# A change to a kernel

A Trainium2 kernel in Tile. Each change is traced through the code before it is run; then its result is given, and at the end why.

## The inputs

From the reference program:

~~~python
D_MODEL = 1024
BATCH = 1
SEQ = 512
DEPTH = 2
GRID_W = 64
CTX_LEN = 256
CHUNK = 64
GLA_HEADS = 4
GLA_DK = 64
GLA_DV = 128
GLA_GATE_RANK = 16
GLA_GATE_TAU = 16.0
ATT_Q_HEADS = 8
ATT_KV_HEADS = 2
ATT_HEAD_DIM = 64
ATT_GROUP = ATT_Q_HEADS // ATT_KV_HEADS
ROPE_AXIS_DIM = ATT_HEAD_DIM // 2
ROPE_THETA = 10000.0
Q_BLOCK = 128
HGRN_HEADS = 8
HGRN_DF = 128
HGRN_DV = D_MODEL // HGRN_HEADS
D_FF = ((8 * D_MODEL + 3 * 256 - 1) // (3 * 256)) * 256
EVEN_SIZES = (GLA_HEADS * GLA_DK, GLA_HEADS * GLA_DK, GLA_HEADS * GLA_DV, GLA_HEADS * GLA_DV, 2 * GLA_GATE_RANK,
              ATT_Q_HEADS * ATT_HEAD_DIM, ATT_KV_HEADS * ATT_HEAD_DIM, ATT_KV_HEADS * ATT_HEAD_DIM)
ODD_SIZES = (HGRN_HEADS * HGRN_DF,) * 3 + (HGRN_HEADS * HGRN_DV,) * 2
EVEN_MIX = GLA_HEADS * GLA_DV + ATT_Q_HEADS * ATT_HEAD_DIM
ODD_MIX = HGRN_HEADS * HGRN_DV
kernel_name = 'hybrid_gla_gqa_hgrn2_prefix_dit'
_drawn_inputs = setup_inputs
def setup_inputs(seed: int = 0) -> dict:
    key = jax.random.key(seed)
    ks = iter(jax.random.split(key, 32))
    n_even, n_odd = (DEPTH + 1) // 2, DEPTH // 2
    D = D_MODEL
    def nrm(shape, scale):
        return scale * jax.random.normal(next(ks), shape, jnp.float32)
    def gain(shape):
        return 1.0 + nrm(shape, 0.02)
    return {
        'x': nrm((BATCH, SEQ, D), 1.0),
        'c': nrm((BATCH, D), 1.0),
        'ctx': nrm((BATCH, CTX_LEN, D), 1.0),
        'c_ctx': nrm((D,), 1.0),
        'mod_w': nrm((DEPTH, D, 6 * D), D ** -0.5),
        'mod_b': nrm((DEPTH, 6 * D), 0.02),
        'norm_pre_mix': gain((DEPTH, D)),
        'norm_post_mix': gain((DEPTH, D)),
        'norm_pre_ffn': gain((DEPTH, D)),
        'norm_post_ffn': gain((DEPTH, D)),
        'even_w_in': nrm((n_even, D, sum(EVEN_SIZES)), D ** -0.5),
        'gla_w_gate': nrm((n_even, 2, GLA_GATE_RANK, GLA_HEADS * GLA_DK), GLA_GATE_RANK ** -0.5),
        'gla_b_gate': nrm((n_even, 2, GLA_HEADS * GLA_DK), 0.02),
        'gla_out_norm': gain((n_even, GLA_DV)),
        'att_q_norm': gain((n_even, ATT_HEAD_DIM)),
        'att_k_norm': gain((n_even, ATT_HEAD_DIM)),
        'even_w_out': nrm((n_even, EVEN_MIX, D), EVEN_MIX ** -0.5),
        'odd_w_in': nrm((n_odd, D, sum(ODD_SIZES)), D ** -0.5),
        'hgrn_lower_bounds': nrm((2, DEPTH, HGRN_HEADS * HGRN_DF), 0.1),
        'hgrn_out_norm': gain((n_odd, HGRN_DV)),
        'odd_w_out': nrm((n_odd, ODD_MIX, D), ODD_MIX ** -0.5),
        'ffn_w_gate': nrm((DEPTH, D, D_FF), D ** -0.5),
        'ffn_w_up': nrm((DEPTH, D, D_FF), D ** -0.5),
        'ffn_w_down': nrm((DEPTH, D_FF, D), D_FF ** -0.5),
    }
def setup_inputs(seed=0):
    import zlib
    import numpy as np
    out = dict(_drawn_inputs(seed))
    spreads = {}
    factors = {'norm_post_mix': 3.838,
     'norm_pre_ffn': 3.491,
     'norm_post_ffn': 12.474,
     'gla_b_gate': 8.0,
     'gla_out_norm': 5.807,
     'att_q_norm': 8.0,
     'att_k_norm': 8.0,
     'hgrn_lower_bounds': 32.142,
     'hgrn_out_norm': 200.0}
    for name, (base, spread) in spreads.items():
        noise = np.random.default_rng([zlib.crc32(name.encode()), seed]).standard_normal(out[name].shape)
        drawn = base * np.exp(spread * noise) if base else spread * noise
        out[name] = jnp.asarray(drawn.astype(out[name].dtype))
    for name, factor in factors.items():
        out[name] = (out[name] * factor).astype(out[name].dtype)
    return out
~~~

## The kernel

This version passes the check below. Parts that the changes do not touch are left out, as marked.

~~~python
from contextlib import ExitStack
import concourse.bass as bass
import concourse.tile as tile
from concourse import mybir
from concourse._compat import with_exitstack
from concourse.masks import make_identity
F32 = mybir.dt.float32
F32R = mybir.dt.float32r
BF16 = mybir.dt.bfloat16
U8 = mybir.dt.uint8
AF = mybir.ActivationFunctionType
ALU = mybir.AluOpType
AX = mybir.AxisListType
PSUM = bass.MemoryType.PSUM
P = 128
D = 1024
KD = D // P
SEQ = 512
CTX = 256
NT = SEQ + CTX
NTT = NT // P
LT = SEQ // P
# ... lines 23 to 25 left out
WU = 1024
R_C, R_CC, R_NPM, R_MB, R_NQM, R_NPF, R_NQF, R_BG, R_LB, R_GG, R_HG, R_END = 0, 8, 16, 32, 128, 144, 160, 176, 180, 212, 213, 214
class Split:
    def __init__(self, net, latpool):
        self.net, self.latpool, self.tiles = net, latpool, {}
# ... lines 31 to 40 left out
class Net:
# ... lines 42 to 46 left out
        self.cst = pool("cst")
        self.wp = pool("wp")
        self.hc = pool("hc")
        self.sm = pool("sm", 4)
        self.ps = pool("ps", space=PSUM)
        self.dr = pool("dr", space=bass.MemoryType.DRAM)
    def pool(self, name, bufs=1):
        return self.tc.tile_pool(name=name, bufs=bufs, reuse_waits="tile")
# ... lines 55 to 58 left out
    def sc_tile(self, name, which=None):
        if which is None:
            self.turn = which = 1 - self.turn
        return self.ps.tile([P, 512], F32, tag=f"sc{which}", bufs=1, name=name)
    def tr_tile(self, name):
        return self.ps.tile([P, 512], F32, tag="tr", bufs=2, name=name)
# ... lines 65 to 67 left out
    def constants(self):
        nc, I, cst = self.nc, self.I, self.cst
        self.ident = cst.tile([P, P], F32, name="ident")
# ... lines 71 to 73 left out
        self.one = cst.tile([P, 1], F32, name="one")
        nc.gpsimd.memset(self.one, 1.0)
        self.col = cst.tile([P, R_END], F32, name="col")
        self.modb = self.col[:, R_MB : R_MB + 96]
        self.col_rows(
            "rows", 0, P, (
                (R_C, I["c"].rearrange("o (k p) -> (o k) p", p=P), 8),
                (R_CC, I["c_ctx"].rearrange("(k p) -> k p", p=P), 8),
                (R_NPM, I["norm_pre_mix"].rearrange("l (k p) -> (l k) p", p=P), 16),
                (R_MB, I["mod_b"].rearrange("l (k p) -> (l k) p", p=P), 96),
            )
        )
        self.scT = cst.tile([P, KD, 32], F32, name="scT")
        nc.gpsimd.memset(self.scT, 0.0)
        nc.scalar.activation(
            self.scT[:, :, 0:2].rearrange("p k r -> p r k"),
# ... lines 90 to 96 stand in the diff
            self.nc.scalar.dma_start(out=rows[at - r0 : at - r0 + n, :], in_=src)
        pt = self.tr_tile(f"pt_{nm}")
        self.nc.tensor.transpose(pt[:, 0 : r1 - r0], rows, self.ident[0 : r1 - r0, 0 : r1 - r0])
        self.nc.vector.tensor_copy(self.col[:, r0:r1], pt[:, 0 : r1 - r0])
    def late_constants(self):
        nc, I, cst = self.nc, self.I, self.cst
        self.col_rows(
            "rows2", R_NQM, R_END, (
                (R_NQM, I["norm_post_mix"].rearrange("l (k p) -> (l k) p", p=P), 16),
                (R_NPF, I["norm_pre_ffn"].rearrange("l (k p) -> (l k) p", p=P), 16),
                (R_NQF, I["norm_post_ffn"].rearrange("l (k p) -> (l k) p", p=P), 16),
                (R_BG, I["gla_b_gate"].rearrange("o d (k p) -> (o d k) p", p=P), 4),
                (R_LB, I["hgrn_lower_bounds"].rearrange("d l (k p) -> (d l k) p", p=P), 32),
                (R_GG, I["gla_out_norm"], 1),
                (R_HG, I["hgrn_out_norm"], 1),
# ... lines 112 to 118 stand in the diff
        nc, cst = self.nc, self.cst
        a0 = self.col[:, R_LB : R_LB + 32].rearrange("p (d l k) -> p d l k", d=2, l=2)
        mx = cst.tile([P, 2, 8], F32, name="lb_mx")
        nc.vector.tensor_tensor(mx, a0[:, :, 0, :], a0[:, :, 1, :], op=ALU.max)
        e = cst.tile([P, 2, 2, 8], F32, name="lb_e")
        for l in range(2):
            nc.vector.tensor_tensor(e[:, :, l, :], a0[:, :, l, :], mx, op=ALU.subtract)
        nc.scalar.activation(e, e, AF.Exp)
        s = cst.tile([P, 2, 8], F32, name="lb_s")
        nc.vector.tensor_tensor(s, e[:, :, 0, :], e[:, :, 1, :], op=ALU.add)
        nc.vector.reciprocal(s, s)
        for l in range(2):
            nc.vector.tensor_tensor(e[:, :, l, :], e[:, :, l, :], s, op=ALU.mult)
        self.lb = cst.tile([P, 2, 8], F32, name="lb")
        nc.vector.tensor_tensor(s, e[:, :, 0, :], e[:, :, 1, :], op=ALU.add)
        nc.vector.tensor_tensor(self.lb, s, e[:, :, 0, :], op=ALU.subtract)
        self.lb1 = cst.tile([P, 2, 8], F32, name="lb1")
# ... lines 136 to 148 stand in the diff
            for j in range(4):
                nc.tensor.matmul(
                    acc[32 * j : 32 * j + 32, :],
                    self.scT[:, k, :],
                    u[j // 2][:, (j % 2) * 512 : (j % 2) * 512 + 512],
                    start=(k == 0),
                    stop=(k == KD - 1),
                    tile_position=(0, 32 * j),
                )
        rows = self.wp.tile([P, WU], F32, tag="mraw", bufs=2, name=f"modrows{l}{g}")[:, :512]
        nc.vector.tensor_copy(rows, acc)
        pt = self.tr_tile(f"modT{l}{g}")
        for b in range(4):
            nc.tensor.transpose(pt[:, b * P : (b + 1) * P], rows[:, b * P : (b + 1) * P], self.ident)
        mc = self.cst.tile([P, 2, 16], F32, name=f"modcol{l}{g}")
        v = pt.rearrange("p (b j s) -> p j b s", b=4, j=4)
        bias = self.modb[:, l * 48 + 16 * g : l * 48 + 16 * g + 16].rearrange("p (j b) -> p j b", j=4)
# ... lines 166 to 171 stand in the diff
        a = self.cst.tile([P, 2, 8], F32, name=f"aff{l}{m_scale}")
        gain = self.col[:, row + 8 * l : row + 8 * l + 8]
        self.nc.vector.scalar_tensor_tensor(
# ... lines 175 to 193 stand in the diff
        ms = self.sm.tile([P, w], F32, tag=f"ms{w}", name="ms")
        nc.vector.tensor_scalar(ms, ss, 1.0 / n, EPS, op0=ALU.mult, op1=ALU.add)
        rs = self.sm.tile([P, w], F32, tag=f"rs{w}", name="rs")
        nc.gpsimd.tensor_tensor(rs, ms, self.neghalf.to_broadcast([P, w]), op=ALU.pow)
        return rs
    def sumsq(self, pool, src):
        junk = pool.tile([P, D], BF16, tag="junk", bufs=1, name="junk")
        ss = self.sm.tile([P, 1], F32, tag="ss", name="ss")
        self.nc.scalar.activation(junk, src, AF.Square, accum_out=ss)
        return ss
    def pre_norm(self, pool, t, xt, A, B, h):
        nc = self.nc
        r = 0 if t < LT else 1
        rs = self.rstd(self.sumsq(pool, xt), D)
        xn = pool.tile([P, D], F32, tag="xn", bufs=2, name=f"xn{t}")
        nc.vector.tensor_scalar(xn, xt, rs, None, op0=ALU.mult)
        tok = slice(t * P, (t + 1) * P)
        for hf in range(2):
            pt = self.tr_tile(f"hT{t}{hf}")
            f = pool.tile([P, 4, P], F32, tag="hf", bufs=2, name=f"hf{t}{hf}")
# ... lines 214 to 225 left out
    def put(self, h, k, tok, f):
        H, L = h.hl(k, tok)
        self.nc.scalar.copy(H, f)
        self.nc.vector.tensor_tensor(L, f, H.bitcast(F32), op=ALU.subtract)
    def post_norm(self, pool, y, x, gv):
        nc = self.nc
        rs = self.rstd(self.sumsq(pool, y), D)
        tmp = pool.tile([P, D], F32, tag="xn", bufs=2, name="pn")
        nc.vector.scalar_tensor_tensor(tmp, y, rs, gv, op0=ALU.mult, op1=ALU.mult)
# ... lines 235 to 246 left out
    def unit_cols(self, w, c0, n=P):
# ... lines 248 to 253 left out
    def gemm_T(self, pt, W, h, groups, o=0):
        for t0, n in groups:
# ... lines 256 to 263 left out
    def nat_units(self, w, c0, n, half):
        src = w[half * 512 : half * 512 + 512, c0 : c0 + n].rearrange("(k p) m -> p k m", p=P)
        if 4 * n <= WU:
            return [self.unit(src, 4, n)]
        return [self.unit(src[:, 2 * q : 2 * q + 2, :], 2, n) for q in range(2)]
    def gemm_nat(self, w, c0, n, h, tiles, evac, psum=None, us=None):
        us = us or self.nat_units(w, c0, n, 0) + self.nat_units(w, c0, n, 1)
        kp = KD // len(us)
        for t0 in tiles:
            pt = (psum or self.mm_tile)("nat").rearrange("p (a b) -> p a b", a=2)
            for a in range(2):
                tok = slice((t0 + a) * P, (t0 + a + 1) * P)
                for k in range(KD):
                    W = us[k // kp]
                    self.mm3(
                        pt[:, a, :n],
                        h.hl(k, tok),
                        (W[0][:, k % kp, :], W[1][:, k % kp, :]),
                        k == 0,
                        k == KD - 1,
                    )
            evac(t0, pt)
    def acc_part(self, units, act, tiles, ys, first, end=None):
        nc = self.nc
        n = len(units)
        for t in tiles:
            pt = self.mm_tile("acc")
            tok = slice(t * P, (t + 1) * P)
            for hf in range(2):
                cs = slice(hf * 512, hf * 512 + 512)
# ... lines 294 to 309 left out
    def scan(self, pool, nm, arr, q, ksum, dscale, f, nt, hpp, V, Sf0, Sb0, final, o_evac):
        nc = self.nc
        N = nt * P
# ... lines 313 to 317 left out
        def rowt(hh):
            return kd * hh if hpp > 1 else 0
        CT = pool.tile([P, ns, 32], F32, tag="CT", bufs=2, name=f"CT{nm}")
        def compact(lhs, rhs, m):
            for hh in range(hpp):
                pc = self.sc_tile(f"pc{nm}")
                pv = pc[:, : nt * 32].rearrange("p (s i) -> p s i", s=nt)
                for t in range(nt):
                    for j in range(4):
                        cs = slice(t * P + 32 * j, t * P + 32 * j + 32)
                        nc.tensor.matmul(
# ... lines 329 to 333 left out
                            tile_position=(rowt(hh), 32 * j),
# ... lines 335 to 342 left out
        while b < P:
# ... lines 344 to 353 left out
            nb = N // (2 * b)
            tv = f[:, :, : 2 * nb].rearrange("p a (n h) -> p a n h", h=2)
            for lo, ohalf, thalf in ((0, 0, 1), (2, 1, 0)):
                dst = blk[:, lo : lo + 2, :, ohalf, :]
                tb = tv[:, :, :, thalf]
                if lo == 2:
                    tb = tb[:, ::-1, :]
                tb = tb[:, :, :, None].to_broadcast([P, 2, nb, b])
# ... lines 362 to 364 left out
        tot = f
        ST = pool.tile([P, ns, P], F32, tag="qk" if hpp > 1 else "ST", bufs=4 if hpp > 1 else 1, name=f"ST{nm}")
        groups = [(hh, t0, min(4, nt - t0)) for hh in range(hpp) for t0 in range(0, nt, 4)]
        for hh, t0, n in groups:
            pb = self.sc_tile(f"pb{nm}").rearrange("p (s i) -> p s i", s=4)
            K64, Q64 = qks[64][rowp(hh), 0, :], qks[64][rowp(hh), 1, :]
# ... lines 371 to 387 stand in the diff
            nc.vector.tensor_copy(ST[ps_, :, 32 * j : 32 * j + 32], CT[ps_, :, :])
        states = [{}, {}]
        ends = []
        for d, S0, a in ((0, Sf0, 0), (1, Sb0, 2)):
            order = list(range(nt)) if d == 0 else list(range(nt))[::-1]
            steps = order if final else order[:-1]
            order = order + [None]
            kn = pool.tile([P, len(steps), P], F32, tag="kn", bufs=1 if hpp > 1 else 2, name=f"kn{nm}{d}")
            prev = S0
            if prev is not None:
                states[d][order[0]] = prev
            pt = self.tr_tile(f"knp{nm}{d}")
            for i, t in enumerate(steps):
                nc.tensor.transpose(pt[:, i * P : (i + 1) * P], arr[:, a, t * P : (t + 1) * P], self.ident)
            nc.scalar.copy(kn, pt[:, : len(steps) * P].rearrange("p (s i) -> p s i", s=len(steps)))
            pd = self.sc_tile(f"pd{nm}{d}").rearrange("p (s v) -> p s v", s=4)
            for i, t in enumerate(steps):
# ... lines 405 to 408 left out
            for i, t in enumerate(steps):
# ... lines 410 to 415 left out
                states[d][order[i + 1]] = S
            ends.append(prev)
        for hh, t0, n in groups:
            po = self.tr_tile(f"po{nm}").rearrange("p (s v) -> p s v", s=4)
            for t in range(t0, t0 + n):
                terms = [(ST[:, hh * nt + t, :], V(t, hh))]
                for d, a in ((0, 3), (1, 1)):
                    S = states[d].get(t)
                    if S is not None:
                        terms.append((arr[rowp(hh), a, t * P : (t + 1) * P], S[rowp(hh), :]))
                for i, (l, r) in enumerate(terms):
                    nc.tensor.matmul(po[:, t - t0, :], l, r, start=(i == 0), stop=(i == len(terms) - 1))
            o_evac(hh, t0, n, po[:, :n, :])
        return ends
    def even_mixer(self, h, mix, zu, last):
        nc, I = self.nc, self.I
        w = I["even_w_in"][0]
# ... lines 433 to 438 stand in the diff
            return natq.rearrange("p t (m n e) -> p t m n e", m=4, n=2)[:, :, :, n, :]
        mg = self.pool("mixg")
        mixg = mg.__enter__()
        tp = self.open_pool("gate")
        zn = tp.tile([P, NTT, 32], F32, name="zn")
        zT = tp.tile([32, NT], F32, name="zT")
        def ev_z(t0, pt):
            nc.scalar.copy(zn[:, t0 : t0 + 2, :], pt[:, :, 0:32])
            nc.scalar.copy(q_part(0)[:, t0 : t0 + 2], pt[:, :, 32:288].rearrange("p t (m e) -> p t m e", m=4))
        with self.tc.issue_after(last):
            self.gemm_nat(w, 1536, 288, h, tiles, ev_z, us=zu)
# ... lines 450 to 453 left out
        for g in range(0, NTT, 4):
            pt = self.tr_tile("zTp")
            n = min(4, NTT - g)
            for i in range(n):
                nc.tensor.transpose(pt[0:32, i * P : (i + 1) * P], zn[:, g + i, :], self.ident)
            nc.vector.tensor_copy(zT[:, g * P : (g + n) * P], pt[0:32, : n * P])
# ... lines 460 to 475 stand in the diff
                else:
                    nc.scalar.copy(t, pt[:, :NT])
                    gk[c] = t
            def ev_v(t0, pt, c0=256 * c):
                nc.scalar.copy(gv[:, t0 : t0 + 2, c0 : c0 + 256], pt[:, :, :256])
# ... lines 481 to 526 stand in the diff
                nc.tensor.matmul(pt, wg[:, d, c * P : (c + 1) * P], zT[:, t0 : t0 + N], start=True, stop=True)
                am = tp.tile([P, 2, SEQ], F32, tag="am", bufs=2, name="am")
                a, m = am[:, 0, :N], am[:, 1, :N]
                nc.scalar.activation(a, pt, AF.Abs, bias=bias)
                nc.scalar.activation(a, a, AF.Exp, scale=-1.0)
                nc.scalar.activation(a, a, AF.Ln, bias=self.one)
                nc.vector.tensor_scalar(m, pt, bias, 0.0, op0=ALU.add, op1=ALU.min)
                nc.vector.tensor_tensor(m, m, a, op=ALU.subtract)
                nc.scalar.activation(f[:, d, :], m, AF.Exp, scale=1.0 / 16.0)
            fs.append(f)
        return fs
    def gla_job(self, gp, c, t0, nt, f, gq, gk, gv, states):
        nc = self.nc
        N = nt * P
        tok = slice(t0 * P, t0 * P + N)
        nm = f"g{c}{t0}"
# ... lines 543 to 548 left out
        def V(t, hh):
            return gv[:, t0 + t, (2 * c + hh) * P : (2 * c + hh + 1) * P]
        def evac(hh, t, n, po):
            nc.scalar.copy(gv[:, t0 + t : t0 + t + n, (2 * c + hh) * P : (2 * c + hh + 1) * P], po)
        s0 = states or (None, None)
        return self.scan(gp, nm, arr, q, k, 2.0, f, nt, 2, V, s0[0], s0[1], t0 >= LT, evac)
    def gated_T(self, pool, src, nh, grow, cat, groups):
        nc = self.nc
        gain = self.col[:, grow : grow + 1]
        for hh in range(nh):
            for t0, n in groups:
                pt = self.tr_tile("catT")
                for i in range(n):
                    nc.tensor.transpose(pt[:, i * P : (i + 1) * P], src(t0 + i, hh), self.ident)
                tok = slice(t0 * P, (t0 + n) * P)
# ... lines 564 to 600 stand in the diff
        kH = ap.tile([P, NT], F32R, tag="kH", name="kH")
        kL = ap.tile([P, NT], F32R, tag="kL", name="kL")
        for t in (4, 5, 0, 1, 2, 3):
            tok = slice(t * P, (t + 1) * P)
            pt = self.tr_tile("qT")
            for m in range(4):
                nc.tensor.transpose(pt[:, m * P : (m + 1) * P], natq[:, t, m * P : (m + 1) * P], self.ident)
            pv = pt.rearrange("p (m i) -> p m i", m=4)
            nc.scalar.copy(qH[:, :, tok], pv)
# ... lines 610 to 617 stand in the diff
            rp = slice(64 * n, 64 * n + 64)
            tok = slice(t * P, (t + 1) * P)
            k0, kn = (0, NT) if t < LT else (SEQ, CTX)
            s = self.mm_tile("S")
            for c0 in range(k0, k0 + kn, 512):
                cn = min(512, k0 + kn - c0)
                self.mm3(
                    s[:, c0 - k0 : c0 - k0 + cn],
                    (qH[rp, m, tok], qL[rp, m, tok]),
                    (kH[rp, c0 : c0 + cn], kL[rp, c0 : c0 + cn]),
                    True,
# ... lines 629 to 644 stand in the diff
                pt = self.tr_tile("pT")
                for i in range(pn):
                    nc.tensor.transpose(pt[:, i * P : (i + 1) * P], p[:, (g + i) * P : (g + i + 1) * P], self.ident)
                dst = pT[:, g : g + pn, :]
                src = pt[:, : pn * P].rearrange("p (c i) -> p c i", c=pn)
                if g == 0:
                    nc.scalar.copy(dst, src)
                else:
                    nc.vector.tensor_copy(dst, src)
            return pT
        for j in range(4):
            for t0, n in ((4, 2), (0, 4)):
                kt = range(NTT) if t0 < LT else range(LT, NTT)
                po = self.sc_tile("attO", 0)
                for i in range(n):
                    pTs = [probs(2 * j + a, t0 + i) for a in range(2)]
                    for ci, c in enumerate(kt):
                        for a in range(2):
                            vs = 128 + 64 * (j // 2)
                            nc.tensor.matmul(
                                po[64 * a : 64 * a + 64, i * P : (i + 1) * P],
                                natk[:, c, vs : vs + 64],
                                pTs[a][:, ci, :],
                                start=(ci == 0),
                                stop=(ci == len(kt) - 1),
                                tile_position=(0, 64 * a),
# ... lines 671 to 677 stand in the diff
        fi = mix.tile([P, NTT, D], F32, name="fio")
        for c0 in range(0, D, 256):
            def ev(t0, pt, c0=c0):
                nc.scalar.copy(fi[:, t0 : t0 + 2, c0 : c0 + 256], pt[:, :, :256])
            self.gemm_nat(w, 3 * D + c0, 256, h, (4, 0, 2), ev)
        with self.pool("hg") as gp:
            ones = gp.tile([P, CTX], F32, tag="ones", name="ones")
            nc.gpsimd.memset(ones, 1.0)
            for hd in range(8):
                f = gp.tile([P, 2, SEQ], F32, tag="f", bufs=2, name=f"f{hd}")
                arr = gp.tile([P, 4, SEQ], F32, tag="arr", bufs=2, name=f"arr{hd}")
                ks = gp.tile([P, SEQ], F32, tag="ks", bufs=1, name=f"ks{hd}")
                S0 = []
                for d in range(2):
                    pt = self.mm_tile(f"ff{hd}{d}")
                    self.gemm_T(pt, self.unit_cols(w, (1 + d) * D + hd * P), h, ((512, 256), (0, 512)))
# ... lines 694 to 714 left out
                    pk = self.tr_tile("kcT")
                    for i in range(2):
                        nc.tensor.transpose(pk[:, i * P : (i + 1) * P], kc[:, i * P : (i + 1) * P], self.ident)
                    kn = gp.tile([P, CTX], F32, tag="kcn", bufs=2, name="kcn")
# ... lines 719 to 737 left out
                def evac(hh, t0, n, po, hd=hd):
                    o = fi[:, 0:LT, hd * P : (hd + 1) * P]
                    nc.scalar.copy(o, po)
                    sq = gp.tile([P, LT, P], F32, tag="sq", bufs=1, name="sq")
                    nc.vector.tensor_tensor(sq, o, o, op=ALU.mult)
                    ss = self.sm.tile([P, LT], F32, tag="ss4", name="ss4")
                    nc.vector.tensor_reduce(ss, sq, axis=AX.X, op=ALU.add)
                    rs = self.rstd(ss, P, LT)
                    nc.vector.tensor_tensor(o, o, rs[:, :, None].to_broadcast([P, LT, P]), op=ALU.mult)
                self.scan(gp, f"h{hd}", arr, q, ks, 1.0, f, LT, 1, V, S0[0], S0[1], False, evac)
        with self.pool("ro") as rp:
            for c0 in range(0, D, 256):
                def eo(t0, pt, c0=c0):
                    s = rp.tile([P, 2, 256], F32, tag="sq", bufs=2, name="silu")
                    nc.scalar.activation(s, pt[:, :, :256], AF.Silu)
                    o = fi[:, t0 : t0 + 2, c0 : c0 + 256]
                    nc.vector.tensor_tensor(o, o, s, op=ALU.mult)
                self.gemm_nat(w, 4 * D + c0, 256, h, (0, 2), eo)
            cat = Split(self, h.latpool)
            self.gated_T(rp, lambda t, hh: fi[:, t, hh * P : (hh + 1) * P], 8, R_HG, cat, ((0, 4),))
        return cat
    def post_pre(self, pp, y, t, gvs, xsrc, xdst, nxt):
        nc = self.nc
        xt = pp.tile([P, D], F32, tag="xt", bufs=2, name=f"xr{t}")
        nc.sync.dma_start(out=xt, in_=xsrc(t))
        self.post_norm(pp, y, xt, gvs[0 if t < LT else 1])
        if xdst is not None:
            nc.sync.dma_start(out=xdst(t), in_=xt)
        if nxt is not None:
            A, B, h = nxt
            self.pre_norm(pp, t, xt, A, B, h)
    def out_proj(self, wop, pp, w, cat, tiles, end):
        units = [self.rows_unit(w, c) if c < 4 else self.rows_unit(w, c, wop) for c in range(KD)]
        for t0 in range(0, len(tiles), 2):
# ... lines 772 to 788 left out
    def ffn(self, fp, yp, l, h, tiles, early, end, extra=()):
# ... lines 790 to 794 left out
        parts = [2] * 9 + [4]
# ... lines 796 to 835 left out
        c0 = 0
# ... lines 837 to 846 left out
    def run(self):
        nc, I, out = self.nc, self.I, self.out
        self.constants()
        x1 = self.dr.tile([NT, D], F32, name="x1")
        x2 = self.dr.tile([NT, D], F32, name="x2")
        def xin(t):
            return I["x"][0, t * P : (t + 1) * P, :] if t < LT else I["ctx"][0, (t - LT) * P : (t - LT + 1) * P, :]
        def xat(x):
            return lambda t: x[t * P : (t + 1) * P, :]
        order = (4, 5, 0, 1, 2, 3)
        lat = (0, 1, 2, 3)
        ha = self.open_pool("ha", "right")
        h = Split(self, ha)
        with self.pool("pre0") as pp:
            xT = pp.tile([P, KD, NT], F32, name="xT")
            for t in order:
                xt = pp.tile([P, D], F32, tag="xt", bufs=6, name=f"xt{t}")
                nc.sync.dma_start(out=xt, in_=xin(t))
                rs = self.rstd(self.sumsq(pp, xt), D)
# ... lines 866 to 878 left out
            for half in range(2):
                ks = slice(4 * half, 4 * half + 4)
                acc = self.sc_tile(f"mod_acc00{half}")[:, :256]
                for k in range(KD):
                    u = pp.tile([P, 2, 512], F32, tag="mraw", bufs=9, name=f"mraw00{half}{k}")
# ... lines 884 to 889 left out
                    for j in range(4):
                        nc.tensor.matmul(
# ... lines 892 to 896 left out
                            tile_position=(0, 32 * j),
# ... lines 898 to 904 left out
                for m in range(2):
                    c0 = 8 * m + 4 * half
                    bias = self.modb[:, c0 : c0 + 4].rearrange("p (j b) -> p j b", j=2)
                    for r in range(2):
                        nc.vector.tensor_tensor(
                            mc[:, r, c0 : c0 + 4].rearrange("p (j b) -> p j b", j=2), v[:, m, :, :, r], bias, op=ALU.add
                        )
                gain = self.col[:, R_NPM + 4 * half : R_NPM + 4 * half + 4]
                nc.vector.scalar_tensor_tensor(
                    A[:, :, ks], self.mod_m(0, 1)[:, :, ks], 1.0, gain[:, None, :].to_broadcast([P, 2, 4]), op0=ALU.add, op1=ALU.mult
                )
                if half == 0:
                    zu += self.nat_units(I["even_w_in"][0], 1536, 288, 0)
                for r, tok in ((1, slice(512, 768)), (0, slice(0, 512))):
                    for k in range(ks.start, ks.stop):
                        x = xT[:, k, tok]
                        if r == 0 and k % 4:
                            nc.scalar.activation(x, x, AF.Identity, bias=B[:, r, k : k + 1], scale=A[:, r, k : k + 1])
                        else:
                            nc.vector.tensor_scalar(x, x, A[:, r, k : k + 1], B[:, r, k : k + 1], op0=ALU.mult, op1=ALU.add)
# ... lines 925 to 940 stand in the diff
        with self.pool("mix0") as mix:
# ... lines 942 to 963 stand in the diff
def tile_hybrid_backbone(ctx: ExitStack, tc: tile.TileContext, I, out, dbg=None):
    Net(ctx, tc, I, out, dbg).run()
_INS = [
    "x", "c", "ctx", "c_ctx", "mod_w", "mod_b", "norm_pre_mix", "norm_post_mix", "norm_pre_ffn", "norm_post_ffn",
    "even_w_in", "gla_w_gate", "gla_b_gate", "gla_out_norm", "att_q_norm", "att_k_norm", "even_w_out",
    "odd_w_in", "hgrn_lower_bounds", "hgrn_out_norm", "odd_w_out", "ffn_w_gate", "ffn_w_up", "ffn_w_down",
]
def constant_arrays():
# ... lines 972 to 976 left out
    tok = np.arange(SEQ)
    inv = np.float32(10000.0) ** (-np.arange(0, 32, 2, dtype=np.float32) / np.float32(32))
    row, col = (tok // 64).astype(np.float32), (tok % 64).astype(np.float32)
    ang = np.concatenate([row[:, None] * inv, col[:, None] * inv], axis=-1).astype(np.float32)
    cs = np.stack([np.cos(ang), np.sin(ang)], axis=1).astype(np.float32)
    rope = np.ascontiguousarray(cs.reshape(LT, P, 2, 32).transpose(1, 0, 2, 3))
    return {"const_masks": masks, "const_rope": rope}
def kernel(**inputs):
# ... lines 985 to 991 left out
    for n, a in src.items():
        a = np.ascontiguousarray(a)
        arrays[f"in_{n}_dram"] = a
        I[n] = nc.dram_tensor(f"in_{n}_dram", a.shape, mybir.dt.from_np(a.dtype), kind="ExternalInput").ap()
# ... lines 996 to 1000 left out
~~~

## The check

Each version is built for the chip and then run in the instruction-level simulator with its race detector on. The run must end, and the outputs must be finite and agree with the reference within bounds. A version can fail by a data race, a semaphore race, a deadlock, NaN or inf, wrong values, a read of memory that it has not written, or a refusal by the build. The simulator fills memory that was never written with NaN and refuses most reads of bytes that still belong to an earlier tile. Tile gives a tile its slot at its first write; tiles of one tag take their slots in the order in which the code first writes them, while other ready work may be reordered; a deadlock over slots is found when the kernel is built.

## Change 1, to the kernel above

~~~diff
--- before.py
+++ after.py
@@ -90,7 +90,7 @@
             self.col[:, R_C : R_C + 16].rearrange("p (r k) -> p r k", r=2),
             AF.Silu,
         )
-        self.modcol = {}
+        self.modcol, self.gates = {}, {}
     def col_rows(self, nm, r0, r1, parts):
         rows = self.wp.tile([P, WU], F32, tag="mraw", bufs=2, name=nm)[: r1 - r0, :P]
         for at, src, n in parts:
@@ -112,7 +112,7 @@
             )
         )
         self.masks = cst.tile([P, 5, 32], U8, name="masks")
-        mf = cst.tile([P, 5, 32], F32, name="masks_f")
+        mf = self.wp.tile([P, WU], F32, tag="mraw", bufs=2, name="masks_f")[:, :160].rearrange("p (m i) -> p m i", m=5)
         nc.scalar.dma_start(out=mf, in_=I["const_masks"])
         nc.vector.tensor_copy(self.masks, mf)
     def lower_bounds(self):
@@ -136,13 +136,13 @@
         nc.vector.tensor_scalar(self.lb1, self.lb, -1.0, 1.0, op0=ALU.mult, op1=ALU.add)
         self.nlb1 = cst.tile([P, 2, 8], F32, name="nlb1")
         nc.vector.tensor_scalar(self.nlb1, self.lb1, -1.0, None, op0=ALU.mult)
-    def mod_group(self, l, g, pool=None, bufs=2):
-        nc = self.nc
-        acc = self.sc_tile(f"mod_acc{l}{g}")
+    def mod_group(self, l, g, which=None):
+        nc = self.nc
+        acc = self.sc_tile(f"mod_acc{l}{g}", which)
         for k in range(KD):
             u = []
             for hf in range(2):
-                r = (pool or self.wp).tile([P, WU], F32, tag="mraw", bufs=bufs, name=f"mraw{l}{g}{k}{hf}")
+                r = self.wp.tile([P, WU], F32, tag="mraw", bufs=2, name=f"mraw{l}{g}{k}{hf}")
                 c0 = 2048 * g + 1024 * hf
                 nc.sync.dma_start(out=r[:, :1024], in_=self.I["mod_w"][l, k * P : (k + 1) * P, c0 : c0 + 1024])
                 u.append(r)
@@ -166,6 +166,8 @@
         for r in range(2):
             nc.vector.tensor_tensor(mc[:, r, :].rearrange("p (j b) -> p j b", j=4), v[:, :, :, r], bias, op=ALU.add)
         self.modcol[l, g] = mc
+        if g:
+            self.gate_rows(l, *((2, R_NQM) if g == 1 else (5, R_NQF)))
     def mod_m(self, l, m):
         return self.modcol[l, m // 2][:, :, 8 * (m % 2) : 8 * (m % 2) + 8]
     def affine(self, l, m_scale, row):
@@ -175,19 +177,20 @@
             a, self.mod_m(l, m_scale), 1.0, gain[:, None, :].to_broadcast([P, 2, 8]), op0=ALU.add, op1=ALU.mult
         )
         return a
-    def gate_row(self, pool, l, m, row, r):
-        nc = self.nc
-        gc = self.sm.tile([P, 8], F32, tag="gc", name=f"gc{l}{m}{r}")
-        nc.vector.tensor_tensor(gc, self.mod_m(l, m)[:, r, :], self.col[:, row + 8 * l : row + 8 * l + 8], op=ALU.mult)
+    def gate_rows(self, l, m, row):
+        nc = self.nc
+        gc = self.sm.tile([P, 2, 8], F32, tag="gc", bufs=2, name=f"gc{l}{m}")
+        gain = self.col[:, row + 8 * l : row + 8 * l + 8]
+        nc.vector.tensor_tensor(gc, self.mod_m(l, m), gain[:, None, :].to_broadcast([P, 2, 8]), op=ALU.mult)
+        pt = self.tr_tile(f"gcT{l}{m}")
+        nc.tensor.transpose(pt[0:16, 0:P], gc.rearrange("p r k -> p (r k)"), self.ident)
+        gt = self.wp.tile([P, WU], F32, tag="mraw", bufs=2, name=f"gt{l}{m}")[0:16, :P]
+        nc.vector.tensor_copy(gt, pt[0:16, 0:P])
+        self.gates[l, m] = self.dr.tile([2, D], F32, name=f"gd{l}{m}")
+        nc.scalar.dma_start(out=self.gates[l, m].rearrange("r (k p) -> (r k) p", p=P), in_=gt)
+    def gate_row(self, pool, l, m, r):
         gv = pool.tile([P, D], F32, tag="gv", bufs=2, name=f"gv{l}{m}{r}")
-        for hf in range(2):
-            pt = self.tr_tile(f"gvp{l}{m}{r}{hf}")
-            for kk in range(4):
-                k = hf * 4 + kk
-                nc.tensor.matmul(
-                    pt[:, kk * P : (kk + 1) * P], gc[:, k : k + 1].to_broadcast([P, P]), self.ident, start=True, stop=True
-                )
-            nc.scalar.copy(gv[:, hf * 512 : hf * 512 + 512], pt)
+        self.nc.scalar.dma_start(out=gv, in_=self.gates[l, m][r : r + 1, :].to_broadcast([P, D]))
         return gv
     def rstd(self, ss, n, w=1):
         nc = self.nc
@@ -371,17 +374,16 @@
             K32, Q32 = qks[32][rowp(hh), 0, :], qks[32][rowp(hh), 1, :]
             for i in range(n):
                 T0 = (t0 + i) * P
-                nc.tensor.matmul(pb[:, i, :], K64[:, T0 : T0 + P], Q64[:, T0 : T0 + P], start=True, stop=True)
-                for j in range(2):
-                    cs = slice(T0 + 64 * j, T0 + 64 * j + 64)
-                    nc.tensor.matmul(
-                        pb[64 * j : 64 * j + 64, i, 64 * j : 64 * j + 64],
-                        K32[:, cs],
-                        Q32[:, cs],
-                        start=True,
-                        stop=True,
-                        tile_position=(rowt(hh), 64 * j),
-                    )
+                for w, K, Q in ((64, K64, Q64), (32, K32, Q32)):
+                    for j in range(P // w):
+                        nc.tensor.matmul(
+                            pb[w * j : w * j + w, i, w * (j ^ 1) : w * (j ^ 1) + w],
+                            K[:, T0 + w * j : T0 + w * j + w],
+                            Q[:, T0 + w * (j ^ 1) : T0 + w * (j ^ 1) + w],
+                            start=True,
+                            stop=True,
+                            tile_position=(rowt(hh), w * j),
+                        )
             nc.scalar.copy(ST[:, hh * nt + t0 : hh * nt + t0 + n, :], pb[:, :n, :])
         for j in range(4):
             ps_ = slice(32 * j, 32 * j + 32)
@@ -433,6 +435,7 @@
         natq = mix.tile([P, NTT, 512], F32, name="natq")
         natk = mix.tile([P, NTT, 256], F32, name="natk")
         gv = mix.tile([P, NTT, 512], F32, name="gvo")
+        og = mix.tile([P, NTT, 512], F32, name="og")
         tiles = (4, 0, 2)
         groups = ((0, 512), (512, 256))
         def q_part(n):
@@ -460,16 +463,17 @@
         fs = [self.gla_gates(mixg, tp, c, zT, wg) for c in range(2)]
         self.lower_bounds()
         tp.release()
-        with self.pool("mods") as mp:
-            self.mod_group(0, 1, mp, 8)
-            self.mod_group(0, 2, mp, 8)
+        def ev_q(t0, pt):
+            nc.scalar.copy(q_part(1)[:, t0 : t0 + 2], pt[:, :, :256].rearrange("p t (m e) -> p t m e", m=4))
+        def ev_kv(t0, pt):
+            nc.scalar.copy(natk[:, t0 : t0 + 2, :], pt[:, :, :256])
         gp = self.open_pool("gla")
         gq, gk, ends = {}, {}, {}
         for c in range(2):
             for x in (c, c + 2):
                 pt = self.mm_tile(f"gqk{x}")
                 self.gemm_T(pt, self.unit_cols(w, x * P), h, groups)
-                t = mixg.tile([P, NT], F32, name=f"gqk{x}")
+                t = mixg.tile([P, NT], F32, tag=f"gqk{x // 2}", bufs=1, name=f"gqk{x}")
                 if x < 2:
                     nc.scalar.mul(t, pt[:, :NT], 0.125)
                     gq[c] = t
@@ -481,46 +485,43 @@
             self.gemm_nat(w, 512 + 256 * c, 256, h, tiles, ev_v)
             for i, (t0, nt) in enumerate(((LT, 2), (0, LT))):
                 ends[c] = self.gla_job(gp, c, t0, nt, fs[c][i], gq[c], gk[c], gv, ends.get(c))
-        def ev_q(t0, pt):
-            nc.scalar.copy(q_part(1)[:, t0 : t0 + 2], pt[:, :, :256].rearrange("p t (m e) -> p t m e", m=4))
-        def ev_kv(t0, pt):
-            nc.scalar.copy(natk[:, t0 : t0 + 2, :], pt[:, :, :256])
         self.gemm_nat(w, 1536 + 288, 256, h, tiles, ev_q)
         self.gemm_nat(w, 1536 + 544, 256, h, tiles, ev_kv)
-        self.att_prep(mix, natq, natk)
+        ogu = self.nat_units(w, 1024, 256, 0) + self.nat_units(w, 1024, 256, 1)
+        self.att_prep(mixg, natq, natk)
+        for c0 in (0, 256):
+            def eo(t0, pt, c0=c0):
+                nc.scalar.activation(og[:, t0 : t0 + 2, c0 : c0 + 256], pt[:, :, :256], AF.Silu)
+            self.gemm_nat(w, 1024 + c0, 256, h, tiles, eo, us=None if c0 else ogu)
         gp.release()
         mg.__exit__(None, None, None)
         self.dump("glao", gv)
         with self.pool("att") as ap:
-            for t0 in tiles:
-                o = gv[:, t0 : t0 + 2, :].rearrange("p t (h v) -> p (t h) v", h=4)
-                sq = ap.tile([P, 8, P], F32, tag="sq", bufs=2, name="sq")
-                nc.scalar.activation(sq, o, AF.Square)
-                ss = self.sm.tile([P, 8], F32, tag="ss8", name="ss8")
-                nc.vector.tensor_reduce(ss, sq, axis=AX.X, op=ALU.add)
-                rs = self.rstd(ss, P, 8)
-                nc.vector.tensor_tensor(o, o, rs[:, :, None].to_broadcast([P, 8, P]), op=ALU.mult)
-            oT = self.attention(ap, natq, natk)
-            for c0 in (0, 256):
-                def eo(t0, pt, c0=c0):
-                    s = ap.tile([P, 2, 256], F32, tag="sq", bufs=2, name="silu")
-                    nc.scalar.activation(s, pt, AF.Tanh, scale=0.5)
-                    nc.vector.scalar_tensor_tensor(s, s, 1.0, pt, op0=ALU.add, op1=ALU.mult)
-                    o = gv[:, t0 : t0 + 2, c0 : c0 + 256]
-                    nc.vector.scalar_tensor_tensor(o, s, 0.5, o, op0=ALU.mult, op1=ALU.mult)
-                self.gemm_nat(w, 1024 + c0, 256, h, tiles, eo, lambda name: self.sc_tile(name, 1))
             cat = Split(self, h.latpool)
-            for tok in (slice(SEQ, NT), slice(0, SEQ)):
-                for j in range(4):
-                    self.put(cat, 4 + j, tok, oT[:, j, tok])
-            self.gated_T(ap, lambda t, hh: gv[:, t, hh * P : (hh + 1) * P], 4, R_GG, cat, ((4, 2), (0, 4)))
+            def readout():
+                for t0 in tiles:
+                    o = gv[:, t0 : t0 + 2, :].rearrange("p t (h v) -> p (t h) v", h=4)
+                    sq = ap.tile([P, 8, P], F32, tag="sq", bufs=2, name="sq")
+                    nc.scalar.activation(sq, o, AF.Square)
+                    ss = self.sm.tile([P, 8], F32, tag="ss8", name="ss8")
+                    nc.vector.tensor_reduce(ss, sq, axis=AX.X, op=ALU.add)
+                    rs = self.rstd(ss, P, 8)
+                    nc.vector.tensor_tensor(o, o, rs[:, :, None].to_broadcast([P, 8, P]), op=ALU.mult)
+                    nc.vector.tensor_tensor(gv[:, t0 : t0 + 2, :], gv[:, t0 : t0 + 2, :], og[:, t0 : t0 + 2, :], op=ALU.mult)
+                self.gated_T(ap, lambda t, hh: gv[:, t, hh * P : (hh + 1) * P], 4, R_GG, cat, ((4, 2), (0, 4)))
+            def heads_done(j, oT, tok):
+                self.put(cat, 4 + j, tok, oT[:, j, tok])
+            self.attention(ap, natq, natk, heads_done)
+            readout()
+            self.mod_group(0, 1, 1)
+            self.mod_group(0, 2, 1)
         return cat
     def gla_gates(self, mixg, tp, c, zT, wg):
         nc = self.nc
         self.tc.keep_in_program_order(nc.scalar.preload_act_table_set("natural_log_exp_and_others"))
         fs = []
         for t0, N in ((SEQ, CTX), (0, SEQ)):
-            f = mixg.tile([P, 2, N], F32, name=f"glaf{c}{t0}")
+            f = mixg.tile([P, 2, N], F32, tag=f"glaf{c}{t0}", bufs=1, name=f"glaf{c}{t0}")
             for d in range(2):
                 bias = self.col[:, R_BG + 2 * d + c : R_BG + 2 * d + c + 1]
                 pt = self.sc_tile(f"logit{c}{d}")[:, :N]
@@ -564,37 +565,47 @@
                 cf = pool.tile([P, 512], F32, tag="sq", bufs=2, name="cf")
                 nc.vector.tensor_scalar(cf[:, : n * P], pt[:, : n * P], gain, None, op0=ALU.mult)
                 self.put(cat, hh, tok, cf[:, : n * P])
-    def att_prep(self, mix, natq, natk):
+    def att_prep(self, mixg, natq, natk):
         nc, I = self.nc, self.I
-        cs = mix.tile([P, LT, 2, 32], F32, name="cs")
+        tab = self.wp.tile([P, WU], F32, tag="mraw", bufs=2, name="rope")
+        cs = tab[:, :256].rearrange("p (t c e) -> p t c e", t=LT, c=2)
+        gn = tab[:, 256:384].rearrange("p (i e) -> p i e", i=2)
         nc.scalar.dma_start(out=cs, in_=I["const_rope"])
-        gn = mix.tile([P, 2, 64], F32, name="gn")
         nc.scalar.dma_start(out=gn[:, 0, :], in_=I["att_q_norm"].to_broadcast([P, 64]))
         nc.scalar.dma_start(out=gn[:, 1, :], in_=I["att_k_norm"].to_broadcast([P, 64]))
-        for t in (4, 5, 0, 1, 2, 3):
+        tab2 = self.wp.tile([P, WU], F32, tag="mraw", bufs=2, name="rope2")
+        rot = mixg.tile([P, 2, 2, LT, 64], F32, tag="glaf00", bufs=1, name="rot")
+        gc, gs = rot[:, 0], rot[:, 1]
+        for g in range(2):
+            gv = gn[:, g, :].rearrange("p (e o) -> p e o", o=2)[:, None, :, :].to_broadcast([P, LT, 32, 2])
+            cb, sb = (cs[:, :, i, :][:, :, :, None].to_broadcast([P, LT, 32, 2]) for i in range(2))
+            gcv, gsv = (x[:, g].rearrange("p t (e o) -> p t e o", o=2) for x in (gc, gs))
+            nc.vector.tensor_tensor(gcv, gv, cb, op=ALU.mult)
+            nc.vector.tensor_tensor(gsv, gv[:, :, :, ::-1], sb, op=ALU.mult)
+            nc.vector.tensor_scalar(gsv[:, :, :, 0], gsv[:, :, :, 0], -1.0, None, op0=ALU.mult)
+        for i, t in enumerate((4, 5, 0, 1, 2, 3)):
+            u = (tab[:, 384:], tab2[:, :640])[i % 2].rearrange("p (h e) -> p h e", e=64)
+            parts = [
+                (i, x.rearrange("p (h e) -> p h e", e=64), slice(lo, lo + n), n)
+                for i, x, lo, n in ((0, natq[:, t, :], 0, 8), (1, natk[:, t, 0:128], 8, 2))
+            ]
             ss = self.sm.tile([P, 10], F32, tag="ss10", name="ss10")
-            parts = []
-            for i, x, lo, n in ((0, natq[:, t, :], 0, 8), (1, natk[:, t, 0:128], 8, 2)):
-                x = x.rearrange("p (h e) -> p h e", e=64)
-                u = mix.tile([P, 8, 64], F32, tag="au", bufs=1, name="au")[:, :n, :]
-                nc.scalar.activation(u, x, AF.Square)
-                nc.vector.tensor_reduce(ss[:, lo : lo + n], u, axis=AX.X, op=ALU.add)
-                parts.append((i, x, lo, n))
+            for _, x, hs, n in parts:
+                nc.scalar.activation(u[:, hs, :], x, AF.Square)
+            nc.vector.tensor_reduce(ss, u, axis=AX.X, op=ALU.add)
             rs = self.rstd(ss, 64, 10)
-            for i, x, lo, n in parts:
-                nc.vector.tensor_tensor(x, x, rs[:, lo : lo + n][:, :, None].to_broadcast([P, n, 64]), op=ALU.mult)
-                nc.vector.tensor_tensor(x, x, gn[:, i, :][:, None, :].to_broadcast([P, n, 64]), op=ALU.mult)
-                if t < LT:
-                    xv = x.rearrange("p h (e o) -> p h e o", o=2)
-                    u = mix.tile([P, 8, 64], F32, tag="au", bufs=1, name="au2")[:, :n, :]
-                    uv = u.rearrange("p h (e o) -> p h e o", o=2)
-                    cb = cs[:, t, 0, :][:, None, :, None].to_broadcast([P, n, 32, 2])
-                    sb = cs[:, t, 1, :][:, None, :].to_broadcast([P, n, 32])
-                    nc.vector.scalar_tensor_tensor(uv[:, :, :, 0], xv[:, :, :, 1], -1.0, sb, op0=ALU.mult, op1=ALU.mult)
-                    nc.vector.tensor_tensor(uv[:, :, :, 1], xv[:, :, :, 0], sb, op=ALU.mult)
-                    nc.vector.tensor_tensor(xv, xv, cb, op=ALU.mult)
-                    nc.vector.tensor_tensor(x, x, u, op=ALU.add)
-    def attention(self, ap, natq, natk):
+            for g, x, hs, n in parts:
+                nc.vector.tensor_tensor(x, x, rs[:, hs][:, :, None].to_broadcast([P, n, 64]), op=ALU.mult)
+                if t >= LT:
+                    nc.vector.tensor_tensor(x, x, gn[:, g, :][:, None, :].to_broadcast([P, n, 64]), op=ALU.mult)
+                    continue
+                xv = x.rearrange("p h (e o) -> p h e o", o=2)
+                uv = u[:, hs, :].rearrange("p h (e o) -> p h e o", o=2)
+                sb = gs[:, g, t, :].rearrange("p (e o) -> p e o", o=2)[:, None, :, :].to_broadcast([P, n, 32, 2])
+                nc.vector.tensor_tensor(uv, xv[:, :, :, ::-1], sb, op=ALU.mult)
+                nc.vector.tensor_tensor(x, x, gc[:, g, t, :][:, None, :].to_broadcast([P, n, 64]), op=ALU.mult)
+                nc.vector.tensor_tensor(x, x, u[:, hs, :], op=ALU.add)
+    def attention(self, ap, natq, natk, done):
         nc, I = self.nc, self.I
         qH = ap.tile([P, 4, NT], F32R, tag="qH", name="qH")
         qL = ap.tile([P, 4, NT], F32R, tag="qL", name="qL")
@@ -610,8 +621,10 @@
             nc.vector.tensor_tensor(qL[:, :, tok], pv, qH[:, :, tok].bitcast(F32), op=ALU.subtract)
             pk = self.tr_tile("kT")
             nc.tensor.transpose(pk[:, 0:P], natk[:, t, 0:128], self.ident)
-            nc.scalar.copy(kH[:, tok], pk[:, 0:P])
-            nc.vector.tensor_tensor(kL[:, tok], pk[:, 0:P], kH[:, tok].bitcast(F32), op=ALU.subtract)
+            nc.scalar.mul(kH[:, tok], pk[:, 0:P], -0.125)
+            nc.vector.scalar_tensor_tensor(
+                kL[:, tok], pk[:, 0:P], -0.125, kH[:, tok].bitcast(F32), op0=ALU.mult, op1=ALU.subtract
+            )
         oT = natq.rearrange("p t c -> p (t c)").rearrange("p (j n) -> p j n", j=4)
         def probs(hd, t):
             n, m = hd // 4, hd % 4
@@ -629,16 +642,14 @@
                     True,
                 )
             mx = self.sm.tile([P, 1], F32, tag="amx", name="amx")
-            nc.vector.tensor_reduce(mx, s[:, :kn], axis=AX.X, op=ALU.max)
-            nm = self.sm.tile([P, 1], F32, tag="anm", name="anm")
-            nc.vector.tensor_scalar(nm, mx, -0.125, None, op0=ALU.mult)
-            p = ap.tile([P, NT], F32, tag="prob", bufs=2, name="prob")
+            nc.vector.tensor_reduce(mx, s[:, :kn], axis=AX.X, op=ALU.min)
+            p = ap.tile([P, NT], F32, tag="prob", bufs=3, name="prob")
             sm = self.sm.tile([P, 1], F32, tag="asm", name="asm")
-            nc.scalar.activation(p[:, :kn], s[:, :kn], AF.Exp, bias=nm, scale=0.125, accum_out=sm)
+            nc.scalar.activation(p[:, :kn], s[:, :kn], AF.Exp, bias=mx, scale=-1.0, accum_out=sm)
             r = self.sm.tile([P, 1], F32, tag="ars", name="ars")
             nc.vector.reciprocal(r, sm)
             nc.vector.tensor_scalar(p[:, :kn], p[:, :kn], r, None, op0=ALU.mult)
-            pT = ap.tile([P, NTT, P], F32, tag="probT", bufs=3, name="probT")
+            pT = ap.tile([P, NTT, P], F32, tag="probT", bufs=4, name="probT")
             nch = kn // P
             for g in range(0, nch, 4):
                 pn = min(4, nch - g)
@@ -671,7 +682,7 @@
                             )
                 tok = slice(t0 * P, (t0 + n) * P)
                 nc.scalar.copy(oT[:, j, tok], po[:, : n * P])
-        return oT
+                done(j, oT, tok)
     def odd_mixer(self, h, mix):
         nc, I = self.nc, self.I
         w = I["odd_w_in"][0]
@@ -925,16 +936,16 @@
                         self.put(h, k, tok, x)
             zu += self.nat_units(I["even_w_in"][0], 1536, 288, 1)
             self.late_constants()
-        def ender(pp, l, m, row, tiles, xsrc, xdst, nxt, latpool):
+        def ender(pp, l, m, tiles, xsrc, xdst, nxt, latpool):
             if nxt is not None:
                 nl, ns, nb, nrow = nxt
                 h = Split(self, latpool)
             done = {}
+            gv = {r: self.gate_row(pp, l, m, r) for r in ((0, 1) if len(tiles) > LT else (0,))}
             def end(y, t):
                 if not done:
-                    done["gv"] = {r: self.gate_row(pp, l, m, row, r) for r in ((0, 1) if len(tiles) > LT else (0,))}
                     done["nxt"] = nxt and (self.affine(nl, ns, nrow), self.mod_m(nl, nb), h)
-                self.post_pre(pp, y, t, done["gv"], xsrc, xdst if xdst(t) is not None else None, done["nxt"])
+                self.post_pre(pp, y, t, gv, xsrc, xdst if xdst(t) is not None else None, done["nxt"])
             return end, nxt and h
         def only_lat(f):
             return lambda t: f(t) if t < LT else None
@@ -942,22 +953,22 @@
             cat = self.even_mixer(h, mix, zu, last.ins)
         hb = self.open_pool("hb")
         with self.pool("wo0") as wop, self.pool("e0") as pp:
-            end, h = ender(pp, 0, 2, R_NQM, order, xin, xat(x1), (0, 4, 3, R_NPF), hb)
+            end, h = ender(pp, 0, 2, order, xin, xat(x1), (0, 4, 3, R_NPF), hb)
             self.out_proj(wop, pp, I["even_w_out"][0], cat, order, end)
         ha.release()
         with self.pool("y1") as yp, self.pool("f0") as fp, self.pool("e1") as pp:
-            end, h1 = ender(pp, 0, 5, R_NQF, order, xat(x1), only_lat(xat(x2)), (1, 1, 0, R_NPM), hb)
+            end, h1 = ender(pp, 0, 5, order, xat(x1), only_lat(xat(x2)), (1, 1, 0, R_NPM), hb)
             mods = [lambda g=g: self.mod_group(1, g) for g in range(3)]
             self.ffn(fp, yp, 0, h, order, (512, 256), end, mods)
         with self.pool("mix1") as mix:
             cat = self.odd_mixer(h1, mix)
         hc = self.open_pool("hc1", "right")
         with self.pool("wo1") as wop, self.pool("e2") as pp:
-            end, h = ender(pp, 1, 2, R_NQM, lat, xat(x2), xat(x1), (1, 4, 3, R_NPF), hc)
+            end, h = ender(pp, 1, 2, lat, xat(x2), xat(x1), (1, 4, 3, R_NPF), hc)
             self.out_proj(wop, pp, I["odd_w_out"][0], cat, lat, end)
         hb.release()
         with self.pool("y3") as yp, self.pool("f1") as fp, self.pool("e3") as pp:
-            end, _ = ender(pp, 1, 5, R_NQF, lat, xat(x1), lambda t: out[0, t * P : (t + 1) * P, :], None, None)
+            end, _ = ender(pp, 1, 5, lat, xat(x1), lambda t: out[0, t * P : (t + 1) * P, :], None, None)
             self.ffn(fp, yp, 1, h, lat, (0, 256), end)
         hc.release()
 @with_exitstack
~~~

### Trace

1. The hunks in order.
- `gates` dict added.
- `mf` moves to `wp` tag "mraw" (2 slots).
- `mod_group` always uses `wp` "mraw", gains `which`, and calls `gate_rows` for g=1,2.
- `gate_rows` writes "gc", a "tr" transpose, `gt` in "mraw" and a DRAM tile. `gate_row` becomes a broadcast DMA.
- `scan`: `pb` is filled by 64- and 32-wide block matmuls.
- New `og`; the "mods" pool goes; `gqk` and `glaf` get tags with bufs=1.
- `even_mixer` is reordered: `ogu`, `att_prep(mixg)`, Silu, `readout`, `heads_done`, late `mod_group`.
- `att_prep`: `tab`, `tab2` in "mraw", `rot` in tag "glaf00".
- `attention`: K scaled by -0.125, min reduce, larger "prob"/"probT", `done` callback.
- `ender` calls `gate_row` at once.

2. `pb` coverage. `pb` is `sc_tile(...)` viewed as [P, 4, 128] fp32, which is 2 KiB, one bank. Before the change `pb[:, i, :]` was written whole by the first matmul. Now, per i, with blocks as (32-row, 32-column) indices:
- w=64, j=0: rows 0:64, columns 64:128.
- w=64, j=1: rows 64:128, columns 0:64.
- w=32: j=0 gives (0,1), j=1 gives (1,0), j=2 gives (2,3), j=3 gives (3,2).

That is 8 + 4 = 12 of 16 blocks. Blocks (0,0), (1,1), (2,2), (3,3) get no write. The next line, `nc.scalar.copy(ST[...], pb[:, :n, :])`, reads all 128 partitions and columns of slots 0..n-1.

3. Do the values matter? `tensor_copy(ST[ps_, :, 32*j:32*j+32], CT[ps_, :, :])` then overwrites exactly these diagonal blocks of `ST`, so the result is unaffected. The question is whether the read itself is refused.

4. Who owns those PSUM bytes? Tags "sc0"/"sc1" have bufs=1 and alternate through `self.turn`. Earlier tiles in them are `mod_acc00{half}`, `logit` and, inside the same `scan`, `pc`.
- First job: c=0, `(LT, 2)`, nt=2, hpp=2, groups (0,0,2) and (1,0,2).
- The copy reads bank columns 0:256. Unwritten: i=0 columns 0:32 on partitions 0:32, through i=1 columns 224:256 on partitions 96:128.
- `pc` wrote columns 0:64 (`nt * 32`) on all four quadrants. `logit` tiles wrote `[:, :N]` up to 512 columns on 128 partitions.

So the diagonal bytes were last written under another tile's name, never under `pb`. `start=True` does not change this: the Trainium skill, PSUM — Partial Sum Buffer, states that it clears the written-bits of the bank and quadrant, not the data, so unwritten bytes keep their old contents. The check refuses most reads of bytes that still belong to an earlier tile. The first scalar copy into `ST` in the first GLA job makes such a read on every schedule.

5. Legality of the new matmuls. Output start partition `w*j` equals the column of `tile_position`; 96 is among the allowed positions. Row tiles differ by hh, and each hh takes its own `pb`, so two row tiles never share a bank. Every matmul has start and stop, so no accumulation group is broken. The written values equal the old ones at the same blocks.

6. Could the build stop earlier on "mraw" slots? Write order in the tag: `rows`, `rows2`, `masks_f`, `tab`, `tab2`, then `mod_group(0,1)` loads, `modrows`, `gt`.
- `masks_f` is freed by its one copy.
- `tab` is first written by the rope DMA, `tab2` at i=1 (t=5) by the Square. Both are live through `att_prep`: two tiles in two slots.
- `ogu` is issued before `att_prep` but consumed after it. The body of `unit` is left out, so its tags cannot be counted. The printed readers of `tab` need `natq` and `natk`, which precede it, and the slot that `rot` takes, which the c=0 latent scan frees ahead of it in the code.
- In `mod_group` each k holds two tiles, both released by that k's four matmuls. `gt` follows `modrows`, whose readers are the earlier transposes.

No cycle shows in the printed lines.

7. `gqk` tags. For c=0, x=0,2 gives tags gqk0, gqk1; for c=1, x=1,3 gives the same tags. The c=1 write waits for the c=0 jobs, which precede it in code and read nothing from c=1. The slot frees in time.

8. `rot` in "glaf00". `glaf00` is c=0, t0=0, [P,2,512] = 4096 bytes. `rot` is 2·2·4·64·4 = 4096 bytes, same pool `mixg`, same bufs. Its first write comes after the c=0 latent scan has released `f`. `gcv` and `gsv` cover both halves for g=0,1 before any read.

9. `att_prep` scratch. `tab[:, 384:]` is 640 wide, 10 heads of 64, disjoint from `cs` (0:256) and `gn` (256:384). Heads 0:8 and 8:10 are both squared before the reduce. Rope: out[e,0] = x0·g0·c − x1·g1·s. `gsv[...,0]` = −g1·s and `uv[...,0]` = x1·gsv0, which agrees; `uv[...,1]` = x0·g0·s also agrees. Whether the reversed 4-dim operands pass the builder is not decided by printed lines.

10. Softmax. s' = −0.125·s, so min s' = −0.125·max s. exp(−s' + min) = exp(0.125·(s − max)), the old value. Scaling by a power of two keeps the hi/lo split exact.

11. `oT` aliases `natq`. All `qT` transposes precede the head loop, and `done` reads `oT[:, j, tok]` just after its copy. `cat` is now allocated while `og` is computed earlier from `h`; the last read of `h` is the Silu gemm, ahead of the first `put`, so the slot wait on `h.latpool` can be met.

12. Gates. `gc` [P,16] transposes to 16 rows ordered (r k), matching `"r (k p) -> (r k) p"`. `mod_m(l,2)` lives in group 1 and `mod_m(l,5)` in group 2, each set on the line before the call. `gates[0,2]` and `gates[0,5]` exist when `even_mixer` returns; layer 1 gates come from `mods` in the first `ffn`, before the third `ender`. The DRAM tile orders its store before the broadcast load. `mod_group(0,·,1)` uses sc1 while `attO` holds sc0.

13. Space. `og` adds 6·512·4 = 12,288 bytes to `mix`; "au", `cs` and `gn` leave (3,584 bytes), the `gqk` sharing saves 6,144, and "prob"/"probT" add 6,144 in "att". The total cannot be formed from the printed lines, so an overflow is possible but unshown.

14. Weighing. A build refusal for space or operands, or a slot cycle through the unseen `unit`, would come first but is only possible. The read in steps 2 to 4 follows from printed lines and holds on every schedule. The forecast is a refused read of the diagonal blocks of `pb`, which still hold an earlier tile's data, at the scalar copy into `ST` in the first GLA job.

Verdict before the run: it reads memory that it has not written, or goes out of bounds (chance of passing: 10 in 100).

### Result

The version read memory that it had not written, or went out of bounds.

~~~text
RuntimeError: Attempt to read data for psum tensor pbg04_1167 (id: 49) accessed memory that's potentially conflicting with
  - logit10_689 (line 62, id: 30)
  - pcg04_1133 (line 62, id: 47)
~~~

## Trying a fix

Steps 2 to 4 found it. The reader is pbg04_1167 (id 49), the c=0, t0=4 job; logit10_689 (id 30) and pcg04_1133 (id 47), both made at line 62, own the four unwritten diagonal blocks. A repair must write those blocks under pb's name.

~~~diff
--- before.py
+++ after.py
@@ -375,13 +375,13 @@
             for i in range(n):
                 T0 = (t0 + i) * P
-                for w, K, Q in ((64, K64, Q64), (32, K32, Q32)):
-                    for j in range(P // w):
+                for x, K, Q in ((1, K64, Q64), (0, K32, Q32)):
+                    for j in range(2):
                         nc.tensor.matmul(
-                            pb[w * j : w * j + w, i, w * (j ^ 1) : w * (j ^ 1) + w],
-                            K[:, T0 + w * j : T0 + w * j + w],
-                            Q[:, T0 + w * (j ^ 1) : T0 + w * (j ^ 1) + w],
+                            pb[64 * j : 64 * j + 64, i, 64 * (j ^ x) : 64 * (j ^ x) + 64],
+                            K[:, T0 + 64 * j : T0 + 64 * j + 64],
+                            Q[:, T0 + 64 * (j ^ x) : T0 + 64 * (j ^ x) + 64],
                             start=True,
                             stop=True,
-                            tile_position=(rowt(hh), w * j),
+                            tile_position=(rowt(hh), 64 * j),
                         )
             nc.scalar.copy(ST[:, hh * nt + t0 : hh * nt + t0 + n, :], pb[:, :n, :])
~~~

For each i, the two K64 products fill the off-diagonal 64-wide blocks and the two K32 products fill the diagonal ones, so all 16 blocks of 32 are written before the copy. The K32 products and their tile positions are those of the passing kernel, and ST's diagonal is still replaced from CT. No tile or byte is added. The build has already accepted slots and space; what remains is a later fault in the attention or gate hunks, which the stopped run may have hidden. Chance of passing: 88 in 100.

The patched version passed the check.

The run confirms that, with all 16 blocks of each slot written, the copy is accepted and the later hunks pass together; none was tested alone, nor was the patched version run on a chip. It cures the fault and gives up the 32-wide products: K32 again fills whole diagonal 64-wide blocks. The try's "A repair must write those blocks" is too strong: copying only the written blocks of `pb` into `ST` would also do, since `CT` fills the diagonal. Its "the four unwritten diagonal blocks" counts one slot: the job named in the message fills two slots of `pb` (`nt` is 2), so eight blocks were unwritten.

## Why change 1 failed

The deciding rule is the check's: most reads of bytes that still belong to an earlier tile, a scalar copy's among them, are refused, even where the copied values are later replaced. In the passing kernel, the matmul into all of `pb[:, i, :]` protected the copy.

Only the checker objects (chip not run). The Trainium skill, PSUM — Partial Sum Buffer, says that unwritten bytes keep old data readable by ScalarE, and `CT` replaces those blocks of `ST`.

The trace in hindsight. The forecast was right, and steps 2 to 4 decided it. Step 6 rested on the left-out `unit`, step 9 on unprinted builder rules, and step 13 formed no total. The run reached the simulator, so the build found no space overflow, no slot cycle and no refused operand. The patched version differs from the failing one only in the `pb` matmuls, so nothing that steps 7 to 12 judged safe failed the check.

To carry over. When a change replaces a full write of a tile in a reused slot with partial writes, list the blocks written and compare them with the extent of every later read, such as an evacuating copy. Most reads of bytes that still belong to an earlier tile, a scalar copy's among them, are refused even if the copied values are overwritten afterwards.
